# A change to a kernel

A Trainium2 kernel in Tile. Each change is traced through the code before it is run; then its result is given, and at the end why.

## The inputs

From the reference program:

~~~python
D_MODEL = 1024
BATCH = 1
SEQ = 256
DEPTH = 2
HEAD_DIM = 64
N_HEADS = D_MODEL // HEAD_DIM
ATTN_WIDTH = N_HEADS * HEAD_DIM
ATTN_SCALE = HEAD_DIM ** -0.5
N_MIXERS = 4
Q_BLOCK = 128
ROW_CHUNK = 128
REL_BUCKETS = 32
REL_MAX_DIST = 2048
DILATED_PAIRS = ((128, 1), (512, 4), (2048, 16))
SB_CLIP = 60.0
NSA_KV_HEADS = 4
NSA_GROUP = N_HEADS // NSA_KV_HEADS
NSA_KV_WIDTH = NSA_KV_HEADS * HEAD_DIM
NSA_CMP_LEN = 32
NSA_CMP_STRIDE = 16
NSA_CMP_HIDDEN = 256
NSA_SEL_BLOCK = 64
NSA_TOP_N = 16
NSA_WINDOW = 512
MOBA_BLOCK = 256
MOBA_TOP_K = 3
N_EXPERTS = 16
N_GROUPS = 4
EXPERTS_PER_GROUP = N_EXPERTS // N_GROUPS
MOE_TOP_K = 2
D_EXPERT = 256
MOE_BLOCK = 256
DEEPNORM_ALPHA = (2 * DEPTH) ** 0.25
DEEPNORM_BETA = (8 * DEPTH) ** -0.25
LN_EPS = 1e-5
NEG_INF = -1e30
FORCED_SCORE = 1e9
GROUP_HEADS = 4
GROUP_WIDTH = D_MODEL // N_GROUPS
HEAD_DIM_2 = GROUP_WIDTH // GROUP_HEADS
MIX_WIDTH = N_GROUPS * GROUP_WIDTH
CONV_WIDTH = 3
RWKV_DECAY_RANK = 64
RET_CHUNK = 128
def setup_inputs(seed=0):
    out = dict(first_inputs(seed))
    for name, value in second_inputs(seed + 1).items():
        if name != "x":
            out[name + "_2"] = value
    return out
def setup_inputs(seed=0):
    import zlib
    import numpy as np
    out = dict(_drawn_inputs(seed))
    spreads = {}
    factors = {'ffn1_norm_2': 3.624,
     'rwkv_w2_f_2': 8.0,
     'rwkv_w2_b_2': 8.0,
     'rwkv_a0_f_2': 4.785,
     'rwkv_a0_b_2': 4.973,
     'rwkv_a2_f_2': 4.368,
     'rwkv_a2_b_2': 4.38,
     'rwkv_k_k_2': 21.942,
     'rwkv_k_a_2': 5.891,
     'rwkv_lnx_g_2': 8.0,
     'rwkv_lnx_b_2': 30.454,
     'ret_gn_g_2': 7.527,
     'mla_q_a_norm_2': 8.0,
     'mla_kv_a_norm_2': 8.0,
     'ffn2_norm_2': 5.382,
     'final_norm_2': 8.29}
    for name, (base, spread) in spreads.items():
        noise = np.random.default_rng([zlib.crc32(name.encode()), seed]).standard_normal(out[name].shape)
        drawn = base * np.exp(spread * noise) if base else spread * noise
        out[name] = jnp.asarray(drawn.astype(out[name].dtype))
    for name, factor in factors.items():
        out[name] = (out[name] * factor).astype(out[name].dtype)
    return out
~~~

## The kernel

This version passes the check below. Parts that the changes do not touch are left out, as marked.

~~~python
import numpy as np
from contextlib import ExitStack
import concourse.bass as bass
import concourse.tile as tile
from concourse import mybir
F32 = mybir.dt.float32
F32R = mybir.dt.float32r
I32 = mybir.dt.int32
AF = mybir.ActivationFunctionType
OP = mybir.AluOpType
AX = mybir.AxisListType
T, D = 256, 1024
ALPHA = float(4 ** 0.25)
LN_EPS = 1e-5
NORM_EPS = 1e-6
GN_EPS = 64e-5
NEG = -1.0e30
SDEC = -float(np.exp(-0.5))
def col_tiles(w, n):
    f = w.shape[1]
    return np.ascontiguousarray(w.reshape(8, 128, f // n, n).transpose(2, 1, 0, 3))
def row_tiles(w, r):
    k, f = w.shape
    return np.ascontiguousarray(w.reshape(k // (128 * r), r, 128, f).transpose(0, 2, 1, 3)).reshape(-1, 128, r * f)
def consts():
# ... lines 26 to 34 left out
    def dil(d):
        return [np.where((d >= 0) & (d <= 128), 0, NEG), np.where((d >= 0) & (d % 4 == 0), 0, NEG),
                np.where((d >= 0) & (d % 16 == 0), 0, NEG)]
    m1 = np.concatenate(dil(d1[::-1]) + dil(d0[::-1]), axis=1).astype(f)
    sb = np.concatenate([d1 > 0, d0 > 0], axis=1)
    wt = np.broadcast_to(np.tile(np.array([4, 3, 2, 1], f), 2), (128, 8))
    rk = np.broadcast_to(np.tile(np.array([3, 2, 1, 0], f), 8), (128, 32))
# ... lines 42 to 51 left out
    hs = np.stack([p < 64, p >= 64], axis=1)
    def rot(n):
        r, h = np.zeros((128, 128), f), n // 2
        for o in range(0, 128, n):
            for k in range(h):
                r[o + h + k, o + k] = -1
                r[o + k, o + h + k] = 1
        return r
# ... lines 60 to 71 left out
def pack(I):
    g = lambda k: np.asarray(I[k])
    P = {}
# ... lines 75 to 139 left out
TURNS = "2131011110111101102111121111311110110011121112110111111111121"
RAW2 = 8
class Net:
    halves = (slice(0, 512), slice(512, 1024))
    def __init__(self, ctx, tc, A):
        self.tc, self.nc, self.A = tc, tc.nc, A
        self.ctx = ctx
        self.nraw = 4
        self.npt = 6
        self.grain = 512
        pool = lambda n, **k: ctx.enter_context(tc.tile_pool(name=n, **k))
        self.cp = pool("cp", bufs=1)
        self.wp = pool("wp", bufs=4)
        self.xp = pool("xp", bufs=2)
        self.rest = None
        self.ps = pool("ps", bufs=2, space=bass.MemoryType.PSUM)
        self.mh = self.cp.tile([128, 8], F32, name="mh")
        self.nc.vector.memset(self.mh, -0.5)
    def psum(self, n):
        self.wide = n
        return self.tc.tile_pool(name="pa", bufs=1, space=bass.MemoryType.PSUM)
    def psA(self):
        return self.pa.tile([128, self.wide], F32, name="psA", bufs=2048 // self.wide)
    def acc(self):
        return [[self.psA() for _ in range(2)] for _ in range(2)]
    def psB(self):
        return self.ps.tile([128, 512], F32, name="psB", bufs=2)
    def psC(self):
        return self.ps.tile([128, 512], F32, name="psC", bufs=2)
    def bcast(self, pool, ap, n, eng=None, **k):
        t = pool.tile([128, n], F32, **k) if pool is not None else self.row()
        (eng or self.nc.scalar).dma_start(out=t, in_=bass.AP(tensor=ap.tensor, offset=ap.offset, ap=[[0, 128], [1, n]]))
        return t
    def fetch(self, ap, piece=1024, ring=None, cut=1024):
        out = []
        for c in range(0, ap.shape[-1], piece):
            n = min(piece, ap.shape[-1] - c)
            raw = ring() if ring else self.wp.tile([128, 1024], F32, name="raw", bufs=self.nraw)
            for o in range(0, n, cut):
                m = min(n, o + cut)
                self.nc.sync.dma_start(out=raw[:, o:m], in_=ap[:, c + o:c + m])
            out.append((raw, n))
        return out
    def parts(self, raws, pool=(), ring=None, grain=None):
        grain = grain or self.grain
        for i, (raw, n) in enumerate(raws):
            hi, lo = ring() if ring else (self.wp.tile([128, 1024], F32R, name="w" + q, bufs=5) for q in ("hi", "lo"))
            for o in range(0, n, grain):
                r = slice(o, min(n, o + grain))
                self.split(hi[:, r], lo[:, r], raw[:, r], i in pool)
            yield hi, lo
    def wload(self, ap, piece=1024):
        n = ap.shape[-1]
        return [next(self.parts(self.fetch(ap[:, c:min(n, c + piece)], piece))) for c in range(0, n, piece)]
    def split(self, hi, lo, src, pool=False):
        self.hi = self.nc.scalar.activation(hi, src, AF.Copy)
        return (self.nc.gpsimd if pool else self.nc.vector).tensor_tensor(out=lo, in0=src, in1=hi.bitcast(F32), op=OP.subtract)
    def mm3(self, out, a, b, start, stop):
        mm = self.nc.tensor.matmul
        mm(out, a[0], b[0], start=start, stop=False)
        mm(out, a[0], b[1], start=False, stop=False)
        mm(out, a[1], b[0], start=False, stop=stop)
    def mm(self, out, a, b, start=True, stop=True):
        return self.nc.tensor.matmul(out, a, b, start=start, stop=stop)
    def proj_b(self, out, w, c0, n, x, ks=range(8)):
        for k in ks:
            s = slice(c0 + k * n, c0 + (k + 1) * n)
            self.mm3(out, (w[0][:, s], w[1][:, s]), (x[0][:, k, :], x[1][:, k, :]), k == 0, k == 7)
    def to_T(self, src, dst, kb, c, n, rev=False):
        nc = self.nc
        for h in range(0, n, 4):
            m = min(4, n - h)
            t = self.psC().rearrange("p (k c) -> p k c", c=128)
            for k in range(m):
                nc.tensor.transpose(t[:, k, :], src[:, (h + k) * 128:(h + k + 1) * 128], self.ident)
            a = dst[0][:, kb + h:kb + h + m, c * 128:(c + 1) * 128]
            b = dst[1][:, kb + h:kb + h + m, c * 128:(c + 1) * 128]
            if rev:
                a, b = a[:, :, ::-1], b[:, :, ::-1]
            self.split(a, b, t[:, :m, :])
    def new_T(self, tag="xT"):
        return tuple(self.sp.tile([128, 8, 256], F32R, name=tag + s, bufs=1) for s in "hl")
    def row(self):
        return self.xp.tile([128, D], F32, name="row", bufs=4)
    def rstd(self, ss, out, scale, eps, n=1):
        nc = self.nc
        nc.vector.tensor_scalar(ss, ss, scale, eps, op0=OP.mult, op1=OP.add)
        nc.gpsimd.tensor_tensor(out=out, in0=ss, in1=self.mh[:, :n], op=OP.pow)
    def rms(self, x, i, dst=None):
# ... lines 229 to 231 left out
        for c in range(2):
# ... lines 233 to 235 left out
            ss = self.xp.tile([128, 4], F32, name="ss", bufs=4)
# ... lines 237 to 246 left out
    def sum(self, out, x, scale, acc, f, c, s):
        a = acc[c][s.start // 512]
        a, b = (x[c][:, s], a) if f == "x" else (a, x[c][:, s])
        return self.nc.vector.scalar_tensor_tensor(out=out[c][:, s], in0=a, scalar=scale, in1=b, op0=OP.mult, op1=OP.add)
    def finish(self):
        if self.rest:
            self.rest()
            self.rest = None
    def new_x(self):
        return [self.xp.tile([128, D], F32, name="x", bufs=4) for _ in range(2)]
    def swiglu(self, x, n, l, ni):
        nc = self.nc
        with self.tc.tile_pool(name="ffn", bufs=1) as sp:
# ... lines 260 to 262 left out
            acc = self.acc()
            def down(f, h, w, c, halves=self.halves):
                cs = slice(c * 128, c * 128 + 128)
                for s in halves:
                    self.mm3(acc[c][s.start // 512], (h[0][:, cs], h[1][:, cs]), (w[0][:, s], w[1][:, s]), f == 0, f == 21)
            hs = [tuple(sp.tile([128, 256], F32R, name="h" + q, bufs=4) for q in "hl") for _ in range(2)]
            w = [q for f in range(2) for q in self.wload(self.A[n + "gu"][l, f])]
            wd = self.wload(self.A[n + "dn"][l, 0])
            for c in range(2):
# ... lines 272 to 276 left out
                sg = sp.tile([128, 256], F32, name="sg", bufs=2)
                nc.scalar.activation(sg, p[:, :256], AF.Silu)
                h = sp.tile([128, 256], F32, name="h", bufs=2)
# ... lines 280 to 286 left out
            for f in range(2, 23):
                if f < 22:
# ... lines 289 to 294 left out
                    sg = sp.tile([128, 256], F32, name="sg", bufs=2)
                    nc.scalar.activation(sg, p[:, 0, :], AF.Silu)
                    h = sp.tile([128, 256], F32, name="h", bufs=2)
                    nc.vector.tensor_tensor(out=h, in0=p[:, 1, :], in1=sg, op=OP.mult)
                    hs = tuple(sp.tile([128, 256], F32R, name="h" + q, bufs=4) for q in "hl")
# ... lines 300 to 313 left out
    def out_proj(self, yT, w, between):
        acc = self.acc()
        for n in range(2):
            for _ in self.out_part(acc, yT, w, n, n == 0, False):
                pass
        wd = [self.wload(w[n]) for n in (2, 3)]
        for c, n in ((0, 2), (0, 3), (1, 2), (1, 3)):
            self.out_rows(acc, yT, wd[n - 2], n, c, False, n == 3)
            if (c, n) == (1, 2):
                between(0, acc[0])
        return acc[1]
    def out_rows(self, acc, yT, wd, kb, c, first, last, then=None, halves=halves):
        for s in halves:
            for j in range(2):
                k, cs = 2 * kb + j, slice(c * 128, c * 128 + 128)
                self.mm3(acc[c][s.start // 512], (yT[0][:, k, cs], yT[1][:, k, cs]), (wd[j][0][:, s], wd[j][1][:, s]), first and j == 0, last and j == 1)
            if then:
                then(c, s)
    def out_part(self, acc, yT, w, kb, first, last, then=None):
        wd = self.wload(w[kb])
        for c in range(2):
            self.out_rows(acc, yT, wd, kb, c, first, last, then)
            yield
    def ln_rows(self, l, i):
        return [self.bcast(None, self.A["ln"][l, 2 * i + j], D, self.nc.sync if i else self.nc.scalar) for j in range(2)]
    def layer_norm(self, z, gb, y, pin=False, late=False):
        nc = self.nc
        keep = self.tc.keep_in_program_order if pin else lambda i: None
        st = y[:, :12].rearrange("p (s i) -> p s i", s=2)
        for s in range(2):
            nc.vector.bn_stats(out=st[:, s, :], in_=z[:, s * 512:(s + 1) * 512])
        m = self.xp.tile([128, 4], F32, name="ss", bufs=4)
        nc.vector.bn_aggr(out=m[:, 0:2], in_=st)
        self.rstd(m[:, 1:2], m[:, 2:3], 1.0, LN_EPS)
        def scale(s):
            return nc.vector.scalar_tensor_tensor(out=y[:, s], in0=z[:, s], scalar=m[:, 0:1], in1=gb[0][:, s], op0=OP.subtract, op1=OP.mult)
        def shift(s):
            self.end = nc.vector.scalar_tensor_tensor(out=y[:, s], in0=y[:, s], scalar=m[:, 2:3], in1=gb[1][:, s], op0=OP.mult, op1=OP.add)
            return self.end
        if late:
            self.steps = scale, shift
        else:
            for f in (scale, shift):
                for s in self.halves:
                    keep(f(s))
        return m
    def attention_out(self, x, yT, w, l):
# ... lines 361 to 369 left out
        def rows(c, acc):
            for s in self.halves:
                nc.vector.scalar_tensor_tensor(out=z[c][:, s], in0=x[c][:, s], scalar=ALPHA, in1=acc[s.start // 512], op0=OP.mult, op1=OP.add)
            xf[c] = self.row()
            for s in self.halves:
                t = self.psC()
                for k in range(4):
                    nc.tensor.transpose(t[:, k * 128:(k + 1) * 128], z[c][:, s.start + k * 128:s.start + (k + 1) * 128], self.ident)
                nc.scalar.activation(xf[c][:, s], t, AF.Copy)
            mv.append(self.layer_norm(z[c], gb, y[c], c == 0, c == 1))
        lg = self.cp1.tile([128, 2, 16], F32, name="lg")
        def product(c):
            for k in range(8):
                self.mm(p[:, :16], xf[c][:, k * 128:(k + 1) * 128], self.gr[:, k, :], k == 0, k == 7)
            nc.vector.scalar_tensor_tensor(out=lg[:, c, :], in0=p[:, :16], scalar=mv[c][:, 2:3], in1=self.br, op0=OP.mult, op1=OP.add)
        acc = self.out_proj(yT, w, rows)
# ... lines 386 to 390 left out
    def first_consts(self, pool):
        nc = self.nc
        t = self.cp.tile([128, 256], F32, name="c0t")
# ... lines 394 to 396 left out
        t = pool.tile([128, 296], F32, name="c1t", bufs=1)
# ... lines 398 to 400 left out
        t = pool.tile([128, 256], F32R, name="c1r", bufs=1)
# ... lines 402 to 404 left out
        self.rw = pool.tile([128, 8, 16], F32, name="rw", bufs=1)
        nc.scalar.dma_start(out=self.rw, in_=self.A["rw"])
        self.rb = self.bcast(pool, self.A["rb"], 16, name="rb", bufs=1)
    def toeplitz(self, pool, dr):
        nc = self.nc
        work = pool.tile([128, 768], F32, name="s", bufs=2)
# ... lines 411 to 416 left out
        d = dr.tile([16, 384], F32, name="reld", bufs=1)
        nc.scalar.dma_start(out=d, in_=f)
        s = d[:, :]
        def load(h):
            t = pool.tile([128, 4, 256], F32, name=f"toep{h}", bufs=1)
            nc.sync.dma_start(out=t, in_=bass.AP(tensor=s.tensor, offset=s.offset + 4 * h * 384, ap=[[1, 128], [384, 4], [1, 256]]))
            return t
        return load
    def attend(self, P, v_of, o, nk, scale, tp=None, po=None):
        nc = self.nc
        pt = self.sp.tile([128, self.npt, 128], F32, name="pt", bufs=self.npt // 2 if self.npt < 6 else 2)
# ... lines 428 to 440 left out
    def evac(self, out, in_):
        self.ev = getattr(self, "ev", 0) + 1
        if self.ev % 2:
            self.nc.scalar.activation(out, in_, AF.Copy)
        else:
            self.nc.vector.tensor_copy(out, in_)
    lanes = tuple((h, slice(h * 64, h * 64 + 64), slice(64 - h * 64, 128 - h * 64)) for h in range(2))
    def stack_q(self, p, qs, place=lambda t: t, view=lambda t: t):
        for h, a, b in self.lanes:
            self.nc.scalar.activation(place(qs[a, h, :]), view(p[a, :256]), AF.Copy, scale=0.125)
        for h, a, b in self.lanes:
            self.nc.vector.scalar_tensor_tensor(out=place(qs[b, h, :]), in0=view(p[a, :256]), scalar=0.125,
                                                in1=place(qs[a, h, :].bitcast(F32)), op0=OP.mult, op1=OP.subtract)
    def stack_k(self, p, ks):
        for h, a, b in self.lanes:
            self.nc.scalar.activation(ks[a, h, 0, :], p[a, :256], AF.Copy)
        for h, a, b in self.lanes:
            self.nc.vector.tensor_tensor(out=ks[a, h, 1, :], in0=p[a, :256], in1=ks[a, h, 0, :].bitcast(F32), op=OP.subtract)
            self.nc.gpsimd.tensor_copy(ks[b, h, :, :], ks[a, h, :, :].bitcast(F32))
    def score(self, out, qs, ks, h, q, n):
        for i in range(2):
            self.mm(out, qs[:, h, q], ks[:, h, i, :n], i == 0, i == 1)
    def load_x(self, eng):
        x = self.new_x()
        for c in range(2):
            eng.dma_start(out=x[c], in_=self.A["x"][c])
        return x
    def dilated(self, c1):
        nc, A = self.nc, self.A
        with self.tc.tile_pool(name="dil", bufs=1) as sp, self.tc.tile_pool(name="dr", bufs=1, space=bass.MemoryType.DRAM) as dr:
# ... lines 471 to 486 left out
            def project(hp, out):
                qs = sp.tile([128, 3, 2, 256], F32R, name="qs", bufs=2)
                ks = sp.tile([128, 3, 2, 2, 256], F32R, name="ks", bufs=2)
                v = sp.tile([128, 2, 384], F32, name="v", bufs=2)
# ... lines 491 to 511 left out
            def scores(hp, hh, qt, qs, ks):
                h, n, q = 2 * hp + hh, 128 * (qt + 1), slice(qt * 128, qt * 128 + 128)
                bm = sp.tile([128, 3, 256], F32, name="bm", bufs=2)
# ... lines 515 to 519 left out
                s = sp.tile([128, 768], F32, name="s", bufs=2)
                mx = self.xp.tile([128, 4], F32, name="ss", bufs=4)
# ... lines 522 to 527 left out
            def attention(hp, qs, ks, v):
                ot = [sp.tile([128, 128], F32, name="ot", bufs=4) for _ in range(2)]
# ... lines 530 to 542 left out
            with self.psum(1024) as self.pa:
                prev = iter(())
                for hp in range(8):
                    cur = []
                    for i, _ in enumerate(project(hp, cur)):
# ... lines 548 to 550 left out
                        if hp == 0 and i == 7:
                            with self.tc.issue_after(self.hi.ins):
                                self.first_consts(c1)
                                md = sp.tile([128, 1152], F32, name="mdil")
# ... lines 555 to 572 left out
    def stick(self, x):
        nc, A = self.nc, self.A
        with self.tc.tile_pool(name="sb", bufs=1) as sp:
            self.sp = sp
            xT = self.new_T()
            v = sp.tile([128, 2, D], F32, name="vs")
            def columns(i, w, c):
                p = self.psB()
                for k in range(8):
                    s = slice(k % 4 * 256, k % 4 * 256 + 256)
                    cs = slice(c * 128, c * 128 + 128)
                    self.mm3(p[:, :256], (xT[0][:, k, cs], xT[1][:, k, cs]), (w[k // 4][0][:, s], w[k // 4][1][:, s]), k == 0, k == 7)
                self.evac(v[:, c, i * 256:i * 256 + 256], p[:, :256])
# ... lines 586 to 592 left out
            mk = sp.tile([128, 2, 2, 384], F32, name="msb")
# ... lines 594 to 596 left out
            def project(hp):
                w = self.wload(A["sqk"][hp])
                qs = sp.tile([128, 2, 256], F32R, name="qs", bufs=3)
                ks = sp.tile([128, 2, 2, 256], F32R, name="ks", bufs=3)
# ... lines 601 to 615 left out
            def weights(qs, ks):
# ... lines 617 to 620 left out
                z, e, s = (sp.tile([128, 768], F32, name=n, bufs=2) for n in ("z", "e", "sc"))
                z3 = z.rearrange("p (h c) -> p h c", h=2)
                for hh, t in enumerate(ps):
                    nc.vector.tensor_scalar(z3[:, hh, :], t, -60.0, 60.0, op0=OP.max, op1=OP.min)
                nc.scalar.activation(e, z, AF.Exp)
# ... lines 626 to 632 left out
            def values(hp, z):
                pt = sp.tile([128, 2, 3, 128], F32, name="pts", bufs=2)
                for hh in range(2):
                    t = self.psC()[:, :384].rearrange("p (k c) -> p k c", c=128)
                    for n, j in enumerate((2, 0, 1)):
                        nc.tensor.transpose(t[:, n, :], z[:, hh, j * 128:j * 128 + 128], self.ident)
                    self.evac(pt[:, hh, :, :], t)
                o = self.psC()
                for hh in range(2):
                    r = slice(hh * 64, hh * 64 + 64)
                    vs = slice(hp * 128 + hh * 64, hp * 128 + hh * 64 + 64)
                    self.mm(o[r, :256], v[:, 0, vs], pt[:, hh, :2, :], True, False)
                    self.mm(o[r, 128:256], v[:, 1, vs], pt[:, hh, 2, :], False, True)
                self.split(yT[0][:, hp, :], yT[1][:, hp, :], o[:, :256])
            with self.psum(512) as self.pa:
                qk, z = {}, {}
                for hp in range(10):
# ... lines 650 to 660 left out
    def hidden(self, p, gw):
        nc, sp = self.nc, self.sp
        sg = sp.tile([128, 256], F32, name="esg", bufs=2)
        nc.scalar.activation(sg, p[:, :256], AF.Silu)
        h = sp.tile([128, 256], F32, name="eh", bufs=2)
        nc.vector.scalar_tensor_tensor(out=h, in0=p[:, 256:], scalar=gw, in1=sg, op0=OP.mult, op1=OP.mult)
        return h
    def hidden_T(self, h):
        t = self.psC()
        for j in range(2):
            self.nc.tensor.transpose(t[:, j * 128:j * 128 + 128], h[:, j * 128:j * 128 + 128], self.ident)
        hT = self.sp.tile([128, 2, 128], F32, name="ehT", bufs=2)
        self.evac(hT, t[:, :256].rearrange("p (j s) -> p j s", j=2))
        return hT
    def router(self, l):
        nc = self.nc
        cp = self.cp1
        gb = cp.tile([128, 2, 8], F32, name="gb")
        nc.sync.dma_start(out=gb, in_=self.A["lnT"][l])
        self.gr = cp.tile([128, 8, 16], F32, name="gr")
        self.br = cp.tile([128, 16], F32, name="br")
        w = cp.tile([128, 8, 16], F32, name="rwb")
        q = cp.tile([128, 2, 16], F32, name="rq")
        for i, t in enumerate((self.gr, w)):
            m = nc.vector.tensor_tensor(out=t, in0=self.rw, in1=gb[:, i, :, None].to_broadcast([128, 8, 16]), op=OP.mult)
            if i == 0:
                self.tc.keep_in_program_order(m)
# ... lines 688 to 693 left out
    def moe(self, x, l):
        nc, A = self.nc, self.A
        v, tt, stt, act = nc.vector, nc.vector.tensor_tensor, nc.vector.scalar_tensor_tensor, nc.scalar.activation
        with self.tc.tile_pool(name="moe", bufs=1) as sp, self.psum(512) as self.pa:
            self.sp = sp
            homes = ["raw"] * 4 + ["whi", "wlo"] * 5 + ["raw2"] * RAW2
            count = iter(range(96))
            def ring():
                n = homes[next(count) % len(homes)]
                if n == "raw2":
                    return sp.tile([128, 1024], F32, name=n, bufs=RAW2)
                return self.wp.tile([128, 1024], F32, name="raw", bufs=4) if n == "raw" else self.wp.tile([128, 1024], F32, name="wf", tag=n, bufs=5)
            pair = lambda n: (2 * n, 2 * n + 1)
            raws = {(e, i): [] for e in range(16) for i in range(2)}
            todo = [(e, i, blocks[e, b][:, c * 1024:c * 1024 + 1024]) for n in range(8)
                    for i, blocks in enumerate((A["egu"][l], A["edn"][l][:, None]))
                    for b in range(2 - i) for c in range(2) for e in pair(n)]
            def fetch(ts):
                for e, i, ap in ts:
                    raws[e, i] += self.fetch(ap, ring=ring)
            fetch(todo[:len(homes)])
            sc = sp.tile([128, 32], F32, name="sc")
            bi = sp.tile([128, 32], F32, name="bi")
            cm = sp.tile([128, 8, 4, 6], F32, name="cm")
# ... lines 718 to 724 left out
            scale, shift = self.steps
            h0, h1 = self.halves
            with self.tc.manual_schedule(engines={mybir.EngineType.DVE}):
                for d in (1, 2, 3):
                    tt(out=cm[:, :, d:, d - 1], in0=b4[:, :, :4 - d], in1=b4[:, :, d:], op=OP.is_ge)
                    tt(out=cm[:, :, :4 - d, 2 + d], in0=b4[:, :, d:], in1=b4[:, :, :4 - d], op=OP.is_gt)
                rk = sp.tile([128, 8, 4], F32, name="rk")
                v.tensor_reduce(out=rk, in_=cm, axis=AX.X, op=OP.add)
                bm = sp.tile([128, 8, 4], F32, name="bm")
                stt(out=bm, in0=rk, scalar=1.5, in1=b4, op0=OP.is_lt, op1=OP.mult)
                gs = sp.tile([128, 8], F32, name="gs")
                v.tensor_reduce(out=gs, in_=bm, axis=AX.X, op=OP.add)
                g2 = gs.rearrange("p (c g) -> p c g", c=2)
                gx = sp.tile([128, 2], F32, name="gx")
                v.tensor_reduce(out=gx, in_=g2, axis=AX.X, op=OP.max)
                val = sp.tile([128, 2, 4], F32, name="val")
                for c in range(2):
                    stt(out=val[:, c, :], in0=g2[:, c, :], scalar=gx[:, c:c + 1], in1=self.wt8[:, :4], op0=OP.is_equal, op1=OP.mult)
                vx = sp.tile([128, 2], F32, name="vx")
                v.tensor_reduce(out=vx, in_=val, axis=AX.X, op=OP.max)
                og = sp.tile([128, 2, 4], F32, name="og")
                tt(out=og, in0=val, in1=vx[:, :, None].to_broadcast([128, 2, 4]), op=OP.is_equal)
                chosen = sp.tile([128, 8, 4], F32R, name="chosen")
                stt(out=chosen, in0=rk, scalar=1.5, in1=og.rearrange("p c g -> p (c g)")[:, :, None].to_broadcast([128, 8, 4]),
                    op0=OP.is_lt, op1=OP.mult)
                ch = chosen.rearrange("p (c g) e -> p c (g e)", c=2)
                scale(h0)
                rp = self.psC()
                self.mm(rp[:, :32], self.tri_r, chosen.rearrange("p g e -> p (g e)"), True, False)
                self.mm(rp[:, 16:32], self.ones_r, ch[:, 0, :], False, True)
                t = self.psC()
                for c in range(2):
                    self.mm(t[:, :16], self.ones_r, ch[:, c, :], c == 0, c == 1)
                rank = sp.tile([128, 2, 16], F32, name="rank")
                tt(out=rank, in0=rp[:, :32].rearrange("p (c e) -> p c e", c=2), in1=ch.bitcast(F32), op=OP.mult)
                P = sp.tile([128, 2, 16, 64], F32R, name="P")
                for c in range(2):
                    self.places(P[:, c, :8], rank[:, c, :8])
                ci = sp.tile([1, 1], I32, name="ci")
                v.tensor_reduce(out=ci, in_=t[0:1, 0:16], axis=AX.X, op=OP.max)
                shift(h0)
                self.split(xs[1][0][:, h0], xs[1][1][:, h0], x[1][:, h0])
# ... lines 767 to 769 left out
                for c in range(2):
                    self.places(P[:, c, 8:], rank[:, c, 8:])
            Pf = P.bitcast(F32)
            gt = sp.tile([128, 2, 16], F32, name="gt")
            tt(out=gt, in0=sc.rearrange("p (c e) -> p c e", c=2), in1=ch.bitcast(F32), op=OP.mult)
            dn = sp.tile([128, 4], F32, name="dn")
            v.tensor_reduce(out=dn[:, 0:2], in_=gt, axis=AX.X, op=OP.add)
            v.reciprocal(dn[:, 2:4], dn[:, 0:2])
            tt(out=gt, in0=gt, in1=dn[:, 2:4, None].to_broadcast([128, 2, 16]), op=OP.mult)
            def gather(k, b, t):
                for c in range(2):
                    for q in range(2):
                        self.mm(t, xs[c][q][:, k * 128:(k + 1) * 128], P[:, c, 8 * b:8 * b + 8, :], c == q == 0, c == q == 1)
                return t
            t0 = [gather(k, 0, self.psB()) for k in range(2)]
            rv = nc.values_load(ci[0:1, 0:1], min_val=0, max_val=256)
            with self.tc.If(rv > 64):
                self.overflow(x, l, rank, gt)
            fetch(todo[len(homes):])
            XT = sp.tile([128, 8, 1024], F32, name="XT")
            for k in range(8):
                self.evac(XT[:, k, :512], t0[k] if k < 2 else gather(k, 0, self.psA()))
            gw = sp.tile([128, 8], F32, name="gw")
            PT = sp.tile([128, 8, 256], F32R, name="PT")
            ys = {}
            def weights():
                t = self.psC()
                for n in range(8):
                    for c in range(2):
                        self.tc.keep_in_program_order(self.mm(t[:, n * 16:n * 16 + 16], Pf[:, c, 2 * n:2 * n + 2, :], gt[:, c, :], c == 0, c == 1))
                for i in range(2):
                    v.tensor_copy(gw[i * 64:i * 64 + 64, :], t[i * 64:i * 64 + 64, i:i + 127:18])
            def up(n):
                p = self.psB()
                for k in range(8):
                    for i, e in enumerate(pair(n)):
                        w = raws[e, 0][k // 2][0]
                        self.mm(p[i * 64:i * 64 + 64, :], XT[:, k, e * 64:e * 64 + 64], w[:, k % 2 * 512:k % 2 * 512 + 512], k == 0, k == 7)
                    if n == 0 and k == 1:
                        weights()
                    if n < 2 and k % 2:
                        j = 4 * n + k // 2
                        self.evac(XT[:, j, 512:], gather(j, 1, self.psA()))
                return p
            def back(acc, c, ns, first, last, parts=(0, 1)):
                for n in ns:
                    for i in parts:
                        for q in range(2):
                            self.mm(acc[i], PT[:, n, c * 128:(c + 1) * 128], ys[n][q][:, self.halves[i]], first and n == ns[0] and q == 0, last and n == ns[-1] and q == 1)
            def add(ns):
                for c in range(2):
                    acc = [self.psA() for _ in range(2)]
                    back(acc, c, ns, True, True)
                    for s, a in zip(self.halves, acc):
                        stt(out=x[c][:, s], in0=x[c][:, s], scalar=1.0 if ns[0] else ALPHA, in1=a, op0=OP.mult, op1=OP.add)
            p = up(0)
            for n in range(8):
                h = self.hidden(p, gw[:, n:n + 1])
                if n < 7:
                    p = up(n + 1)
                hT = self.hidden_T(h)
                y = [self.psA() for _ in range(2)]
                for i in range(2):
                    for j in range(2):
                        for r, e in enumerate(pair(n)):
                            r = slice(r * 64, r * 64 + 64)
                            self.mm(y[i][r, :], hT[:, j, r], raws[e, 1][j][0][:, self.halves[i]], j == 0, j == 1)
                t = self.psC()
                for c in range(2):
# ... lines 839 to 842 left out
                if n == 7:
                    acc = [self.psA() for _ in range(2)], [self.psB() for _ in range(2)]
                    for c in range(2):
                        back(acc[c], c, (6,), True, False)
                ys[n] = tuple(sp.tile([128, D], F32R, name="ye" + q, tag="y" + q, bufs=3) for q in "hl")
                for s, a in zip(self.halves, y):
                    self.split(ys[n][0][:, s], ys[n][1][:, s], a)
            for i in range(2):
                for c in range(2):
                    back(acc[c], c, (7,), False, True, (i,))
            y, gb = self.new_x(), self.ln_rows(l, 1)
            for c in range(2):
                with self.tc.issue_after(self.end.ins) if c else ExitStack():
                    for s, a in zip(self.halves, acc[c]):
                        tt(out=x[c][:, s], in0=x[c][:, s], in1=a, op=OP.add)
                if c == 0:
                    self.layer_norm(x[0], gb, y[0], True)
        self.rest = lambda: self.layer_norm(x[1], gb, y[1])
        return y
    def places(self, out, rank):
        n = rank.shape[-1]
        return self.nc.vector.tensor_tensor(out=out, in0=self.iota[:, None, :64].to_broadcast([128, n, 64]),
                                            in1=rank[:, :, None].to_broadcast([128, n, 64]), op=OP.is_equal)
    def xparts(self, x):
        xs = [tuple(self.sp.tile([128, D], F32R, name="xs" + q, tag="y" + q, bufs=3) for q in "hl") for _ in range(2)]
        for s in self.halves:
            self.split(xs[0][0][:, s], xs[0][1][:, s], x[0][:, s])
        return xs
    def overflow(self, x, l, rank, gt):
        nc, v, sp = self.nc, self.nc.vector, self.sp
        g2 = sp.tile([128, 2, 16], F32, name="gt2")
        v.scalar_tensor_tensor(out=g2, in0=rank, scalar=64.5, in1=gt, op0=OP.is_gt, op1=OP.mult)
        XT = sp.tile([128, 8, 1024], F32, name="XTo", tag="XT")[:, :, :256]
        for c in range(2):
            for k in range(0, 8, 4):
                t = self.psC()
                for j in range(4):
                    nc.tensor.transpose(t[:, j * 128:j * 128 + 128], x[c][:, (k + j) * 128:(k + j) * 128 + 128], self.ident)
                self.evac(XT[:, k:k + 4, c * 128:c * 128 + 128], t.rearrange("p (j s) -> p j s", j=4))
        y = self.acc()
        def load(ap):
            for j in range(2):
                raw = self.row()
                nc.sync.dma_start(out=raw, in_=ap[:, j * 1024:j * 1024 + 1024])
                yield raw
        for e in range(16):
            p = [self.psC() for _ in range(2)]
            for b in range(2):
                for j, w in enumerate(load(self.A["egu"][l, e, b])):
                    for i in range(2):
                        k = 4 * b + 2 * j + i
                        for c in range(2):
                            self.mm(p[c], XT[:, k, c * 128:c * 128 + 128], w[:, i * 512:i * 512 + 512], k == 0, k == 7)
            hs = [self.hidden(p[c], g2[:, c, e:e + 1]) for c in range(2)]
            hs = [self.hidden_T(h) for h in hs]
            for j, w in enumerate(load(self.A["edn"][l, e])):
                for c in range(2):
                    for i in range(2):
                        self.mm(y[c][i], hs[c][:, j, :], w[:, self.halves[i]], e == 0 and j == 0, e == 15 and j == 1)
        for c in range(2):
            for s, a in zip(self.halves, y[c]):
                v.scalar_tensor_tensor(out=x[c][:, s], in0=a, scalar=1.0 / ALPHA, in1=x[c][:, s], op0=OP.mult, op1=OP.add)
    def second_consts(self, pool):
        nc = self.nc
        W = 768 + 160 + 32 + 128 + 2 + 256 + 1536 + 2
        t = pool.tile([128, W], F32, name="c2t", bufs=1)
        nc.scalar.dma_start(out=t, in_=self.A["c2"])
        o = [0]
        def take(n):
            o[0] += n
            return t[:, o[0] - n:o[0]]
        g = [take(384).rearrange("p (a t) -> p a t", a=3) for _ in range(2)]
        self.gmask = [a[:, None, :, :].to_broadcast([128, 1, 3, 128]) for a in g]
        self.nmask = g[0][:, :1, :].to_broadcast([128, 4, 128])
        self.lmask = [take(32)[:, None, :].to_broadcast([128, 8, 32]) for _ in range(5)]
        self.id32 = take(32)[:, None, :].to_broadcast([128, 8, 32])
        self.bd, self.hsel, self.r64, self.r32 = take(128), take(2), take(128), take(128)
        self.decay = take(1536).rearrange("p (h i) -> p h i", h=4)
        inv = take(2)
        work = self.row()
        pi = work[:, :256].bitcast(I32)
        ap = self.A["pos"]
        nc.gpsimd.dma_start(out=pi, in_=bass.AP(tensor=ap.tensor, offset=ap.offset, ap=[[0, 128], [1, T]]))
        pf = work[:, 256:512]
        nc.vector.tensor_copy(pf, pi)
        self.cs = []
        c1 = 6.28125
        c2 = float(np.float32(2 * np.pi - c1) - np.float32(2 * np.pi - c1) % np.float32(2.0 ** -21))
        c3 = float(2 * np.pi - c1 - c2)
        for i in range(2):
            a = work[:, 512:768]
            nc.vector.tensor_scalar(a, pf, inv[:, i:i + 1], None, op0=OP.mult)
            for s in range(2):
                n = work[:, 768:]
                nc.vector.tensor_scalar(n, a, 1.0 / (2 * np.pi), 0.25 * (1 - s), op0=OP.mult, op1=OP.add)
                nc.vector.tensor_scalar(n, n, 12582912.0, None, op0=OP.add)
                nc.vector.tensor_scalar(n, n, -12582912.0, None, op0=OP.add)
                r = pool.tile([128, T], F32, name=f"rot{i}{s}", bufs=1)
                nc.vector.scalar_tensor_tensor(out=r, in0=n, scalar=-c1, in1=a, op0=OP.mult, op1=OP.add)
                nc.vector.scalar_tensor_tensor(out=r, in0=n, scalar=-c2, in1=r, op0=OP.mult, op1=OP.add)
                nc.vector.scalar_tensor_tensor(out=r, in0=n, scalar=-c3, in1=r, op0=OP.mult, op1=OP.add)
                if s == 0:
                    nc.vector.tensor_scalar(r, r, np.pi / 2, None, op0=OP.add)
                nc.vector.tensor_scalar(r, r, -3.1415925, 3.1415925, op0=OP.max, op1=OP.min)
                nc.scalar.activation(r, r, AF.Sin)
                self.cs.append(r)
    def mixers(self, x, l):
        nc, A = self.nc, self.A
        v, act, gp = nc.vector, nc.scalar.activation, nc.gpsimd
        tt, stt, ts = v.tensor_tensor, v.scalar_tensor_tensor, v.tensor_scalar
        with self.tc.tile_pool(name="mix", bufs=1) as sp:
            self.sp = sp
            bufs = {"t": 8, "kk": 2, "rq": 4, "la": 4, "u": 2, "S": 4, "R": 4, "U": 4, "ss8": 4, "f8": 6, "fac": 4, "KA": 4, "BE": 4,
                    "w5": 2}
            def new(name, n=256, dt=F32):
                return sp.tile([128, n] if isinstance(n, int) else n, dt, name=name, bufs=bufs.get(name, 1))
# ... lines 959 to 965 left out
            lnxg, lnxb, gng = (pb[:, None, i * 256:(i + 1) * 256].to_broadcast([128, 2, 256]) for i in range(3))
            w2, a2, g2 = (sw[:, i * 256:(i + 1) * 256] for i in range(3))
            hb = new("hb", 12)
            ts(hb, pp[:, 6:18], 0.5, None, op0=OP.mult)
            xT = self.new_T()
            self.rms(x, 3 * l + 1, xT)
            blocks = {}
            def chunk_parts(i):
                b = i // 2
                if b not in blocks:
                    blocks[b] = self.wload(A["wb"][l, b]) if b < 10 else self.wload(A["wc"][l])
                p = self.psA()
                n = 128 if i < 21 else 32
                self.proj_b(p[:n, :256], blocks[b][i % 2], 0, n, xT, range(4))
                yield
                self.proj_b(p[:n, :256], blocks[b][i % 2], 0, n, xT, range(4, 8))
                return p
            def whole(g):
                while True:
                    try:
                        next(g)
                    except StopIteration as e:
                        return e.value
            chunk = lambda i: whole(chunk_parts(i))
            def rows(i, dst):
                w = self.wload(A["wa"][l, i])
                for c in range(2):
                    yield from rows_of(w, c, dst)
            def rows_of(w, c, dst):
                p = self.psA()
                for k in range(8):
                    s = slice(k % 4 * 256, k % 4 * 256 + 256)
                    cs = slice(c * 128, c * 128 + 128)
                    self.mm3(p[:, :256], (xT[0][:, k, cs], xT[1][:, k, cs]), (w[k // 4][0][:, s], w[k // 4][1][:, s]), k == 0, k == 7)
                    if k == 3:
                        yield
                dst(c, p[:, :256])
                yield
            halves = lambda a: a.rearrange("p (c t) -> p c t", c=2)
            chs = lambda c: slice(c * 128, c * 128 + 128)
            vt = new("vt", [128, 2, 256])
            early = [(self.wload(A["wa"][l, 0]), vt)]
            def start(c):
                for w, a in early:
                    for _ in rows_of(w, c, lambda c, p: self.evac(a[:, c, :], p)):
                        pass
# ... lines 1012 to 1019 left out
            for h in range(2):
                w4 = self.row().rearrange("p (d a t) -> p d a t", d=2, a=2)
                LL = self.row()[:, :516].rearrange("p (d c t) -> p d c t", d=2, c=2)
                for d in range(2):
# ... lines 1024 to 1028 left out
                    for i in range(2):
                        act(wa[d, h][:, i, :], p[:, i * 256:(i + 1) * 256], AF.Tanh, scale=0.5,
                            bias=hb[:, 4 * i + 2 * d + h:4 * i + 2 * d + h + 1])
                    raw = new("t", 258).rearrange("p (c t) -> p c t", c=2)
                    gp.memset(raw[:, :, 128 * d:128 * d + 1], 0.0)
                    for c in range(2):
                        o, i = raw[:, c, inc(d)], wa[d, h][:, 0, chs(c)]
                        if d:
                            o, i = o[:, ::-1], i[:, ::-1]
                        v.tensor_tensor_scan(out=o, data0=i, data1=self.ones, initial=0.0, op0=OP.add, op1=OP.add)
                    e = LL[:, d]
                    tt(out=e, in0=raw, in1=raw[:, :, 64 - d:65 - d].to_broadcast([128, 2, 129]), op=OP.subtract)
                    f = fac[d, h] = new("fac", 1)
                    tt(out=f, in0=e[:, d, 128 * (1 - d):128 * (1 - d) + 1], in1=e[:, 1 - d, 128 * d:128 * d + 1], op=OP.subtract)
                    act(f, f, AF.Exp, scale=0.5 * SDEC)
                    BE[d, h] = new("BE")
                    act(halves(BE[d, h]), e[:, :, inc(d)], AF.Exp, scale=-0.5 * SDEC)
                    act(e, e, AF.Exp, scale=0.5 * SDEC)
                    E[d, h] = e
# ... lines 1048 to 1062 left out
            for d, h in both:
                kd = new("t") if d else ks[h]
                ts(kd, wa[d, h][:, 1, :], -1.0, hb[:, 10 + h:11 + h], op0=OP.add, op1=OP.mult)
                stt(out=kd, in0=kd, scalar=1.0, in1=kT[h], op0=OP.add, op1=OP.mult)
                KA[d, h] = new("KA")
                tt(out=KA[d, h], in0=kd, in1=BE[d, h], op=OP.mult)
# ... lines 1069 to 1123 left out
            def rope32(p, n, q):
                t = new("t")
                self.evac(q[:n, :], p[:n, :256])
                p = self.psB()
                self.mm(p[:n, :256], self.r32[:n, :n], q[:n, :])
                tt(out=t[:n, :], in0=p[:n, :256], in1=sinm[:n, :], op=OP.mult)
                gp.tensor_tensor(out=q[:n, :], in0=q[:n, :], in1=cosm[:n, :], op=OP.mult)
                gp.tensor_tensor(out=q[:n, :], in0=q[:n, :], in1=t[:n, :], op=OP.add)
            def pieces():
# ... lines 1133 to 1157 left out
                def head(h):
                    r = slice(h % 2 * 64, h % 2 * 64 + 64)
                    ST = []
# ... lines 1161 to 1171 left out
                def silu2(c, p):
                    act(rg[:, c, :], p, AF.Tanh, scale=0.5)
                    stt(out=rg[:, c, :], in0=rg[:, c, :], scalar=1.0, in1=p, op0=OP.add, op1=OP.mult)
# ... lines 1175 to 1254 left out
                def parts():
                    for h in range(2):
                        self.split(yT[0][:, h, :], yT[1][:, h, :], u[h])
                    yield from self.out_part(acc, yT, A["wo"][l], 0, True, False)
                    for c in range(2):
                        self.to_T(rows8(yr)[:, c, :], yT, 4, c, 2)
                    yield from self.out_part(acc, yT, A["wo"][l], 2, False, False)
# ... lines 1262 to 1293 left out
            def fill():
                for _ in range(int(next(turns))):
                    next(todo, None)
            NT = new("NT", [128, 16, 128])
            F, H = new("F", [128, 16, 128]), new("H", [128, 8, 64])
# ... lines 1299 to 1314 left out
            G = {}
            def products(stage, d, hp):
                c = chunk_of(stage, d)
                t = self.row().rearrange("p (h a t) -> p h a t", h=2, a=4)
                for hh in two:
                    ar = AR[d, hp][half(hh), c, :, :]
                    p = self.psC()
                    self.mm(p[:, :256], KA[d, hp][half(hh), chs(c)], ar)
                    self.mm(p[:, 256:384], BE[d, hp][half(hh), chs(c)], ar[:, 1, :])
                    tt(out=t[:, hh:hh + 1, :3, :], in0=p[:, :384].rearrange("p (h a t) -> p h a t", h=1, a=3),
                       in1=self.gmask[d], op=OP.mult)
                G[stage, d, hp] = t
# ... lines 1327 to 1401 left out
            S, R, U = {}, {}, {}
# ... lines 1403 to 1487 left out
def build(tc, A, out, first=0, last=7):
    with ExitStack() as ctx:
# ... lines 1490 to 1492 left out
        with tc.tile_pool(name="c1", bufs=1) as c1:
# ... lines 1494 to 1500 left out
        net.pa = ctx.enter_context(net.psum(512))
        c2 = ctx.enter_context(tc.tile_pool(name="c2", bufs=1))
# ... lines 1503 to 1515 left out
def kernel(**inputs):
# ... lines 1517 to 1519 left out
    arrays, A = {}, {}
    for name, a in pack(inputs).items():
        a = np.ascontiguousarray(a)
        arrays[f"in_{name}_dram"] = a
        A[name] = nc.dram_tensor(f"in_{name}_dram", a.shape, mybir.dt.from_np(a.dtype), kind="ExternalInput").ap()
    out = nc.dram_tensor("out_0_dram", (2, 128, D), F32, kind="ExternalOutput").ap()
# ... lines 1526 to 1530 left out
~~~

## The check

Each version is built for the chip and then run in the instruction-level simulator with its race detector on. The run must end, and the outputs must be finite and agree with the reference within bounds. A version can fail by a data race, a semaphore race, a deadlock, NaN or inf, wrong values, a read of memory that it has not written, or a refusal by the build. The simulator fills memory that was never written with NaN and refuses most reads of bytes that still belong to an earlier tile. Tile gives a tile its slot at its first write; tiles of one tag take their slots in the order in which the code first writes them, while other ready work may be reordered; a deadlock over slots is found when the kernel is built.

## Change 1, to the kernel above

~~~diff
--- before.py
+++ after.py
@@ -782,9 +782,6 @@
                         self.mm(t, xs[c][q][:, k * 128:(k + 1) * 128], P[:, c, 8 * b:8 * b + 8, :], c == q == 0, c == q == 1)
                 return t
             t0 = [gather(k, 0, self.psB()) for k in range(2)]
-            rv = nc.values_load(ci[0:1, 0:1], min_val=0, max_val=256)
-            with self.tc.If(rv > 64):
-                self.overflow(x, l, rank, gt)
             fetch(todo[len(homes):])
             XT = sp.tile([128, 8, 1024], F32, name="XT")
             for k in range(8):
@@ -821,8 +818,13 @@
                     acc = [self.psA() for _ in range(2)]
                     back(acc, c, ns, True, True)
                     for s, a in zip(self.halves, acc):
-                        stt(out=x[c][:, s], in0=x[c][:, s], scalar=1.0 if ns[0] else ALPHA, in1=a, op0=OP.mult, op1=OP.add)
+                        if ns[0]:
+                            tt(out=z[c][:, s], in0=z[c][:, s], in1=a, op=OP.add)
+                        else:
+                            stt(out=z[c][:, s], in0=x[c][:, s], scalar=ALPHA, in1=a, op0=OP.mult, op1=OP.add)
+            z = self.new_x()
             p = up(0)
+            rv = nc.values_load(ci[0:1, 0:1], min_val=0, max_val=256)
             for n in range(8):
                 h = self.hidden(p, gw[:, n:n + 1])
                 if n < 7:
@@ -850,14 +852,17 @@
             for i in range(2):
                 for c in range(2):
                     back(acc[c], c, (7,), False, True, (i,))
-            y, gb = self.new_x(), self.ln_rows(l, 1)
+            gb = self.ln_rows(l, 1)
+            with self.tc.If(rv > 64):
+                self.overflow(x, z, l, rank, gt)
+            y = self.new_x()
             for c in range(2):
                 with self.tc.issue_after(self.end.ins) if c else ExitStack():
                     for s, a in zip(self.halves, acc[c]):
-                        tt(out=x[c][:, s], in0=x[c][:, s], in1=a, op=OP.add)
+                        tt(out=z[c][:, s], in0=z[c][:, s], in1=a, op=OP.add)
                 if c == 0:
-                    self.layer_norm(x[0], gb, y[0], True)
-        self.rest = lambda: self.layer_norm(x[1], gb, y[1])
+                    self.layer_norm(z[0], gb, y[0], True)
+        self.rest = lambda: self.layer_norm(z[1], gb, y[1])
         return y
     def places(self, out, rank):
         n = rank.shape[-1]
@@ -868,40 +873,37 @@
         for s in self.halves:
             self.split(xs[0][0][:, s], xs[0][1][:, s], x[0][:, s])
         return xs
-    def overflow(self, x, l, rank, gt):
+    def overflow(self, x, z, l, rank, gt):
         nc, v, sp = self.nc, self.nc.vector, self.sp
         g2 = sp.tile([128, 2, 16], F32, name="gt2")
         v.scalar_tensor_tensor(out=g2, in0=rank, scalar=64.5, in1=gt, op0=OP.is_gt, op1=OP.mult)
-        XT = sp.tile([128, 8, 1024], F32, name="XTo", tag="XT")[:, :, :256]
+        XT = sp.tile([128, 8, 1024], F32, name="XTo", tag="XT")
+        def load(ap):
+            for j in range(2):
+                raw = self.wp.tile([128, 1024], F32, name="raw", bufs=self.nraw)
+                nc.sync.dma_start(out=raw, in_=ap[:, j * 1024:j * 1024 + 1024])
+                yield raw
         for c in range(2):
+            xT = XT[:, :, c * 128:c * 128 + 128]
             for k in range(0, 8, 4):
                 t = self.psC()
                 for j in range(4):
                     nc.tensor.transpose(t[:, j * 128:j * 128 + 128], x[c][:, (k + j) * 128:(k + j) * 128 + 128], self.ident)
-                self.evac(XT[:, k:k + 4, c * 128:c * 128 + 128], t.rearrange("p (j s) -> p j s", j=4))
-        y = self.acc()
-        def load(ap):
-            for j in range(2):
-                raw = self.row()
-                nc.sync.dma_start(out=raw, in_=ap[:, j * 1024:j * 1024 + 1024])
-                yield raw
-        for e in range(16):
-            p = [self.psC() for _ in range(2)]
-            for b in range(2):
-                for j, w in enumerate(load(self.A["egu"][l, e, b])):
+                self.evac(xT[:, k:k + 4, :], t.rearrange("p (j s) -> p j s", j=4))
+            y = [self.psA() for _ in range(2)]
+            for e in range(16):
+                p = self.psC()
+                for b in range(2):
+                    for j, w in enumerate(load(self.A["egu"][l, e, b])):
+                        for i in range(2):
+                            k = 4 * b + 2 * j + i
+                            self.mm(p, xT[:, k, :], w[:, i * 512:i * 512 + 512], k == 0, k == 7)
+                hT = self.hidden_T(self.hidden(p, g2[:, c, e:e + 1]))
+                for j, w in enumerate(load(self.A["edn"][l, e])):
                     for i in range(2):
-                        k = 4 * b + 2 * j + i
-                        for c in range(2):
-                            self.mm(p[c], XT[:, k, c * 128:c * 128 + 128], w[:, i * 512:i * 512 + 512], k == 0, k == 7)
-            hs = [self.hidden(p[c], g2[:, c, e:e + 1]) for c in range(2)]
-            hs = [self.hidden_T(h) for h in hs]
-            for j, w in enumerate(load(self.A["edn"][l, e])):
-                for c in range(2):
-                    for i in range(2):
-                        self.mm(y[c][i], hs[c][:, j, :], w[:, self.halves[i]], e == 0 and j == 0, e == 15 and j == 1)
-        for c in range(2):
-            for s, a in zip(self.halves, y[c]):
-                v.scalar_tensor_tensor(out=x[c][:, s], in0=a, scalar=1.0 / ALPHA, in1=x[c][:, s], op0=OP.mult, op1=OP.add)
+                        self.mm(y[i], hT[:, j, :], w[:, self.halves[i]], e == 0 and j == 0, e == 15 and j == 1)
+            for s, a in zip(self.halves, y):
+                v.tensor_tensor(out=z[c][:, s], in0=z[c][:, s], in1=a, op=OP.add)
     def second_consts(self, pool):
         nc = self.nc
         W = 768 + 160 + 32 + 128 + 2 + 256 + 1536 + 2
~~~

### Trace

1. The hunks, in order.
- Hunk 1: the `values_load` and the `tc.If` block leave the place after `t0`. The block's uses of tags "XT", "row", psA and psC leave with it.
- Hunk 2: `add` writes a new pair `z = self.new_x()` (tag "x", pool xp, `bufs=4`) instead of `x`. `rv` is loaded after `up(0)`.
- Hunk 3: `gb` (two "row" tiles) comes first, then the `If` block, then `y = self.new_x()`. The last sums and both `layer_norm` calls use `z`.
- Hunk 4: `overflow` runs per chunk `c`. Weights come from tag "raw" of wp. It takes two psA tiles per chunk and one psC tile `p` per expert, and adds into `z`.

2. Values. Before, the block added a/ALPHA to `x` and `add` scaled by ALPHA later. Now `z = ALPHA*x + a` is written when `ns[0]` is 0, later groups are added, and the overflow sum enters unscaled. The algebra agrees. `x` is no longer modified, so the transposes in the block read the original `x`. The calls of `add` sit in lines 839 to 842, which are left out. The printed `back(acc[c], c, (6,), True, False)` leaves pairs 0 to 5 to `add`, and the old `1.0 if ns[0] else ALPHA` is right only when the group with pair 0 comes first. That group writes both halves of both `z[c]` before any read of `z`.

3. Tag "x", four slots. At entry `x[0]` and `x[1]` hold two. `z` takes two more at its first write. `y[0]` is first written by `bn_stats` in `layer_norm(z[0], gb, y[0], True)` and needs a fifth. Is one free? The last readers of `x` are the transposes inside the block and the first `add`, both before that point. `x[0]` and `x[1]` are released after the block, and `y[0]`, `y[1]` take those slots. Whether `attention_out` keeps another "x" tile alive is in lines left out. This closes on the printed lines.

4. Tags "XT", "row" and "raw". `XTo` shares the single slot of "XT". The last reader of `XT` is `up(7)`, issued at n = 6, outside and before the block, so the slot frees. `gb` holds two of four "row" slots across the block, and the block no longer calls `self.row()`. For "raw": 96 fetches run over 22 homes, and "raw" gets indices 0-3, 22-25, 44-47, 66-69 and 88-91. Pair 7 is indices 84 to 95, with `egu` at 84-91. So the last four "raw" tiles are read by `up(7)` only and are free before the block. Inside it each weight tile is read by two matmuls and released.

5. psC inside the block, two slots. Per chunk there are two transpose tiles, each emptied by `evac`. Per expert `p` is written, `hidden` reads it, then `hidden_T` takes `t`. At most two are live. The groups are e = 0, k = 0..7 and so on up to e = 15, each with start at k = 0 and stop at k = 7 in its own bank. Nothing blocks here.

6. psA at the block. `self.psum(512)` gives `bufs=2048 // self.wide` = 4 slots of one bank. With psB (2) and psC (2) all 8 banks are taken, so no fifth psA slot exists. The loop by hand:
- n = 0: `y` takes two slots, freed by `self.split(ys[n]...)`. Gathers pass through briefly.
- Middle trips: `add` takes two slots per chunk, freed by its sum.
- n = 7: `y` takes two. Then `acc = [self.psA() for _ in range(2)], [self.psB() for _ in range(2)]` makes `acc[0]` two psA tiles and `acc[1]` both psB tiles. `back(acc[c], c, (6,), True, False)` writes them.
- The splits at the end of n = 7 release the loop's `y`.
`acc[0]` and `acc[1]` are read only by `tt(out=z[c][:, s], in0=z[c][:, s], in1=a, op=OP.add)`, which now stands after the block. A Tile `If` block is scheduled as one unit, so these reads cannot move into it; and the sums update `z[c]`, which the block updates too, so they cannot move ahead of it. At the block's entry psA has two slots held and two free.

7. Does the block fit in two psA slots? c = 0: `y = [self.psA() for _ in range(2)]` takes both at the first down matmuls of e = 0. They accumulate to e = 15, j = 1, and are read by `v.tensor_tensor(out=z[c][:, s], in0=z[c][:, s], in1=a, op=OP.add)`. c = 1: two new psA tiles, first written after those of c = 0 in code order. They need the slots of c = 0. The sums of c = 0 depend on `z[0]`, written before the block, and on c = 0's matmuls, and on nothing of c = 1. So the slots free. The old `self.acc()` with four tiles would not have fitted; the per-chunk loop does. The block calls no `psB`, which matters because `acc[1]` holds both slots.

8. Bank conflicts and open groups. `acc` groups are closed by `back(acc[c], c, (7,), False, True, (i,))` before the block. Live tiles own separate banks. The Trainium skill, PSUM — Partial Sum Buffer, states that a first matmul clears written-bits only in its own bank and leaves data alone, so `acc` survives the block. Each new sum has one PSUM input, on VectorE, which is legal. Matmul outputs are 512 fp32 columns, one bank.

9. Small tiles and `rv`. `esg`, `eh`, `ehT` have two slots each and are free after n = 7; one of each is live per expert. `g2` reads `rank` and `gt`, both written long before. `ci` is written in the manual section before the load. The register now lives from `up(0)` to the block; the Trainium skill does not say how long a loaded value may be held.

10. Ordering edges. `self.tc.issue_after(self.end.ins)` for c = 1 refers to the last `shift` of `layer_norm(z[0], ...)`, after the block, on VectorE. The pinned instructions there are also after the block. `self.rest` reads `z[1]` and `gb` from xp, which outlives the moe pool. `evac` parity shifts between engines, and both may read PSUM. No tag grows: `z` and the block's "raw" tiles use existing slots, provided `self.nraw` is still 4 as set in `__init__`.

11. Weighing. No fault is certain. The riskiest new access is the first write of the c = 1 psA tiles inside the block while `acc[0]` holds two of four slots. It is closed by the per-chunk `v.tensor_tensor(out=z[c][:, s], ...)` that releases the c = 0 pair. Next is the first write of `y[0]`, closed by the end of `x` reads in the block. The remaining risk is a slot deadlock from unprinted lines. The forecast is a pass.

Verdict before the run: it passes the check (chance of passing: 70 in 100).

### Result

The version deadlocked.

~~~text
DeadlockException: Deadlock detected!
Tile psA_4805 (needed by I-4789, BassTileConditionalBlock from kernel.py::856) is waiting for a slot of tag 'psA' (without tag= or offset=, a tile's tag is its name) of pool 'pa' (bufs=4); only 2 of that tag's slots are held (by psA_4759, psA_4760), but this control-flow block can't start until as many are free as its body uses.
If the tiles on a line above must be live at the same time, raise bufs= for their tag or give some of them another tag.
  line 1528, in kernel: with tile.TileContext(nc) as tc:
~~~

## Trying a fix

The message says the conditional block cannot start: pool 'pa' has 4 slots of 'psA', 2 are held by psA_4759 and psA_4760, and the body wants more than the 2 left. The holders match acc[0], written at n = 7 and read only by the sums after the block. Inside overflow, `y = [self.psA() for _ in range(2)]` runs once per chunk, so the body has four psA tiles. The block is admitted as a unit, so the release of the c = 0 pair inside it does not help: 2 + 4 > 4. Moving the `If` below the writes of acc, with that line in the `c` loop, set it off. A repair must make the body use two psA tiles. Making the pair once, before the loop, does so without more PSUM, whose 8 banks are all taken.

~~~diff
--- before.py
+++ after.py
@@ -884,4 +884,5 @@
                 nc.sync.dma_start(out=raw, in_=ap[:, j * 1024:j * 1024 + 1024])
                 yield raw
+        y = [self.psA() for _ in range(2)]
         for c in range(2):
             xT = XT[:, :, c * 128:c * 128 + 128]
@@ -891,5 +892,4 @@
                     nc.tensor.transpose(t[:, j * 128:j * 128 + 128], x[c][:, (k + j) * 128:(k + j) * 128 + 128], self.ident)
                 self.evac(xT[:, k:k + 4, :], t.rearrange("p (j s) -> p j s", j=4))
-            y = [self.psA() for _ in range(2)]
             for e in range(16):
                 p = self.psC()
~~~

The body now has two psA tiles and two slots are free, so 2 + 2 = 4 fits. Chunk 1 starts its groups with start set and overwrites the pair after the sums of chunk 0 have read it, an order Tile derives from the tile accesses. psC, "raw", "XT", "esg", "eh" and "ehT" must also be free at the block; their earlier readers all precede it. A fault hidden by this deadlock, in left-out lines or tag "x", is the remaining risk. Chance of passing: 80 in 100.

The patched version passed the check.

The pass confirms that two psA tiles in the body fit beside `acc[0]`; the patched version was not run on a chip. The patch cures the fault for the check and keeps the whole change. The first matmuls of chunk 1 into the pair wait until chunk 0's sums have read it, as two free slots would require anyway. That a repair "must make the body use two psA tiles" is too strict: by the printed dataflow, the sums that read `acc[0]` could also stand ahead of the block and free its two slots, though that was not run. Whether `rv > 64` held in the run is not shown, so the pass need not cover the values that the block computes.

## Why change 1 failed

The deciding rule comes from the message: for the tiles that its body creates, a control-flow block can't start until as many slots "are free as its body uses" (likely at most the tag's `bufs`), so slots released inside the body do not count. The passing kernel's `y = self.acc()` also took four, but its block stood right after `t0`, which lives in psB, before the printed lines of `moe` write any psA tile. The dataflow itself needs two banks at a time.

On a chip. The build stops while the instructions are being ordered, so no program exists and nothing reaches a chip.

The trace in hindsight. Step 7 went wrong: "So the slots free. The old `self.acc()` with four tiles would not have fitted; the per-chunk loop does." The remark on the old `self.acc()` is true of the new place; the rest assumed that a release inside an `If` body also lowers the number of slots that must be free before the block starts. Step 6 held the facts: the block is one unit, two slots held, two free. Step 11 named this access as the riskiest and closed it on that assumption.

Steps 4, 5 and 9 use the same reuse argument for "raw", psC and `esg`, `eh`, `ehT`. It did no harm there: steps 4 and 9 count all slots of "raw", `esg`, `eh` and `ehT` free at entry. Step 5 did not count the psC slots at entry, and the lines that read the last psC tile before the block are left out. The patched version keeps the body's lines for these tags and passes, so the demand is likely capped at `bufs`. The counts of step 4 (22 homes, 96 fetches, indices 84 to 91) recount correctly.

To carry over. When a `tc.If` block is moved, its loops are reshaped or the tiles that live across it change, count for each tag all tiles that its body creates, likely up to the tag's `bufs`, and compare with the slots free at entry. Tiles written before the block and read after it, by reads that cannot move ahead of it, are held throughout, and release inside the body does not lower the demand.
